# A change to a kernel

A Trainium2 kernel in Tile. Each change is traced through the code before it is run; then its result is given, and at the end why.

## The inputs

From the reference program:

~~~python
D_MODEL = 2048
BATCH = 1
SEQ = 512
DEPTH = 2
N_MIXERS = 2
N_POOL_LAYERS = (DEPTH + 1) // 2
N_ATTN_LAYERS = DEPTH // 2
EPS = 1e-6
POOL_WINDOWS = (2, 4, 8, 16)
N_POOL_GROUPS = 4
POOL_GROUP_DIM = D_MODEL // N_POOL_GROUPS
POOL_IN = 2 * D_MODEL
N_HEADS = 16
HEAD_DIM = D_MODEL // N_HEADS
ATTN_WIDTH = N_HEADS * HEAD_DIM
ROT_DIM = HEAD_DIM // 4
IDX_HEADS = 16
IDX_DIM = 64
IDX_ROT = IDX_DIM // 4
ROPE_THETA = 500000.0
TOP_K_MAX = 256
Q_BLOCK = 128
ATTN_SPLITS = (ATTN_WIDTH, 2 * ATTN_WIDTH, 3 * ATTN_WIDTH, 4 * ATTN_WIDTH,
               4 * ATTN_WIDTH + IDX_HEADS * IDX_DIM,
               4 * ATTN_WIDTH + IDX_HEADS * IDX_DIM + IDX_DIM)
ATTN_IN = 4 * ATTN_WIDTH + IDX_HEADS * IDX_DIM + IDX_DIM + IDX_HEADS
kernel_name = "hybrid_pool_dsa_adaln_trunk"
_drawn_inputs = setup_inputs
def setup_inputs(seed: int = 0) -> dict:
    key = jax.random.key(seed)
    ks = jax.random.split(key, 13)
    D = D_MODEL
    x = jax.random.normal(ks[0], (BATCH, SEQ, D), jnp.float32)
    c = jax.random.normal(ks[1], (BATCH, D), jnp.float32)
    positions = jnp.broadcast_to(jnp.arange(SEQ, dtype=jnp.int32)[None, :], (BATCH, SEQ))
    norm_g = 1.0 + 0.02 * jax.random.normal(ks[2], (DEPTH, D), jnp.float32)
    mod_w = 0.5 * D ** -0.5 * jax.random.normal(ks[3], (DEPTH, D, 3 * D), jnp.float32)
    mod_b = 0.02 * jax.random.normal(ks[4], (DEPTH, 3 * D), jnp.float32)
    pool_w_in = D ** -0.5 * jax.random.normal(ks[5], (N_POOL_LAYERS, D, POOL_IN), jnp.float32)
    pool_w_grp = POOL_GROUP_DIM ** -0.5 * jax.random.normal(
        ks[6], (N_POOL_LAYERS, N_POOL_GROUPS, POOL_GROUP_DIM, POOL_GROUP_DIM), jnp.float32)
    pool_scale = 1.0 + 0.1 * jax.random.normal(ks[7], (N_POOL_LAYERS, D), jnp.float32)
    pool_w_out = D ** -0.5 * jax.random.normal(ks[8], (N_POOL_LAYERS, D, D), jnp.float32)
    attn_w_in = D ** -0.5 * jax.random.normal(ks[9], (N_ATTN_LAYERS, D, ATTN_IN), jnp.float32)
    attn_w_out = ATTN_WIDTH ** -0.5 * jax.random.normal(
        ks[10], (N_ATTN_LAYERS, ATTN_WIDTH, D), jnp.float32)
    final_g = 1.0 + 0.02 * jax.random.normal(ks[11], (D,), jnp.float32)
    return {"x": x, "c": c, "positions": positions, "norm_g": norm_g,
            "mod_w": mod_w, "mod_b": mod_b, "pool_w_in": pool_w_in,
            "pool_w_grp": pool_w_grp, "pool_scale": pool_scale,
            "pool_w_out": pool_w_out, "attn_w_in": attn_w_in,
            "attn_w_out": attn_w_out, "final_g": final_g}
def setup_inputs(seed=0):
    import zlib
    import numpy as np
    out = dict(_drawn_inputs(seed))
    spreads = {}
    factors = {'norm_g': 7.994, 'mod_b': 3.595, 'pool_scale': 3.127, 'final_g': 2.903}
    for name, (base, spread) in spreads.items():
        noise = np.random.default_rng([zlib.crc32(name.encode()), seed]).standard_normal(out[name].shape)
        drawn = base * np.exp(spread * noise) if base else spread * noise
        out[name] = __import__('jax').numpy.asarray(drawn.astype(out[name].dtype))
    for name, factor in factors.items():
        out[name] = (out[name] * factor).astype(out[name].dtype)
    return out
~~~

## The kernel

This version passes the check below.

~~~python
from collections import deque
from contextlib import ExitStack
import concourse.bass as bass
import concourse.tile as tile
from concourse import mybir
from concourse._compat import with_exitstack
from concourse.masks import make_identity
F32 = mybir.dt.float32
F32R = mybir.dt.float32r
I32 = mybir.dt.int32
AF = mybir.ActivationFunctionType
OP = mybir.AluOpType
PSUM = bass.MemoryType.PSUM
DRAM = bass.MemoryType.DRAM
D = 2048
T = 512
KT = D // 128
EPS = 1e-6
HEADS = 16
IHEADS = 16
TOP_K = 128
ATTN_SCALE = 128 ** -0.5
IDX_SCALE = (16 ** -0.5) * (64 ** -0.5)
NEG = -1e30
GONE = -3e38
IW = 368
LOOK = 2
NH0 = 1
NH1 = 1
NH2 = 1
NS = 3.4
NC = 1
TWO_PI = 6.283185307179586
MAGIC = 12582912.0
C1 = 6.28125
C2 = 0.00193500518798828125
C3 = TWO_PI - C1 - C2
FREQ32 = [1.0, 0.44036659598350525, 0.1939227432012558, 0.08539710193872452,
          0.03760603070259094, 0.016560440883040428, 0.007292664609849453,
          0.0032114461064338684, 0.0014142135623842478, 0.0006227724370546639,
          0.00027424818836152554, 0.00012076973507646471, 5.3182957344688475e-05,
          2.34199997066753e-05, 1.0313385246263351e-05, 4.541670477919979e-06]
FREQ16 = [1.0, 0.1939227432012558, 0.03760603070259094, 0.007292664609849453,
          0.0014142135623842478, 0.00027424818836152554, 5.3182957344688475e-05,
          1.0313385246263351e-05]
@with_exitstack
def trunk(ctx, tc, xT, cols, crow, pos, modT, win, wgrp, wout0, widx, wgate, wqkv, wout1, out):
    nc = tc.nc
    mm = nc.tensor.matmul
    cp = ctx.enter_context(tc.tile_pool(name="cp", bufs=1))
    hp = ctx.enter_context(tc.tile_pool(name="hp", bufs=1))
    wp = ctx.enter_context(tc.tile_pool(name="wp", bufs=2))
    tp = ctx.enter_context(tc.tile_pool(name="tp", bufs=1))
    dp = ctx.enter_context(tc.tile_pool(name="dp", bufs=1, space=DRAM))
    ps = ctx.enter_context(tc.tile_pool(name="ps", bufs=1, space=PSUM))
    turn = [0]
    def bank4():
        return ps.tile([128, 512], F32, name="acc", tag="acc", bufs=4)
    def att():
        return ps.tile([128, 512], F32, name="att", tag="att", bufs=3)
    def misc():
        return ps.tile([128, 512], F32, name="misc", tag="misc", bufs=1)
    def bank():
        turn[0] += 1
        return bank4() if turn[0] % 7 < 4 else att()
    def tmp(shape=(128, 528)):
        return tp.tile(list(shape), F32, name="tmp", tag="tmp", bufs=4)
    cl = cp.tile([128, 160], F32, name="cl")
    ng, mb_ = cl[:, 0:32], cl[:, 32:128]
    pscale, fg = cl[:, 128:144], cl[:, 144:160]
    ones = cp.tile([128, 128], F32, name="ones")
    nc.gpsimd.memset(ones, 1.0)
    ident = cp.tile([128, 128], F32, name="ident")
    make_identity(nc, ident)
    b1 = cp.tile([128, 2, KT], F32, name="b1")
    Ac = cp.tile([128, 2, KT], F32, name="Ac")
    Bc = cp.tile([128, 2, KT], F32, name="Bc")
    Gc = cp.tile([128, 2, KT], F32, name="Gc")
    acc = cp.tile([128, T], F32, name="acc")
    rbc = cp.tile([128, T], F32, name="rbc")
    corr = cp.tile([128, 4, 16], F32, name="corr")
    for g in range(4):
        w = 2 << g
        for t in range(w - 1):
            nc.gpsimd.memset(corr[:, g, t:t + 1], w / (t + 1.0))
    bg = deque()
    done = set()
    hot = deque()
    debt = [0.0]
    def step(n=1, nhot=1):
        for _ in range(nhot):
            if hot:
                hot.popleft()()
        debt[0] += n() if callable(n) else n
        while debt[0] >= 1.0:
            debt[0] -= 1.0
            if bg:
                bg.popleft()()
    def drain():
        while hot:
            hot.popleft()()
        while bg:
            bg.popleft()()
    def ensure(label):
        while label not in done:
            bg.popleft()()
    def unit(src, w):
        st = wp.tile([128, 2, w], F32, name="st", tag="st", bufs=3)
        nc.sync.dma_start(st, src)
        wh = wp.tile([128, 2, w], F32R, name="wh", tag="wh", bufs=3)
        nc.scalar.copy(wh, st)
        wl = wp.tile([128, 2, w], F32R, name="wl", tag="wl", bufs=3)
        nc.vector.tensor_tensor(wl, st, wh.bitcast(F32), op=OP.subtract)
        return wh, wl
    groups = [(0, 1), (1, 3), (3, 6), (6, 8)]
    chunks = [0, 1, 4, 2, 5, 3, 6, 7]
    plan = [(win[c, kp], 512) for k0, k1 in groups for c in chunks for kp in range(k0, k1)]
    plan += [(wgrp[g, kp], 512) for g in range(4) for kp in range(2)]
    plan += [(wout0[c, kp], 512) for c in (0, 1, 2, 3, 2, 3) for kp in range(8)]
    plan += [(wgate[0, kp], 512) for kp in range(8)]
    plan += [(widx[0, kp], IW) for kp in range(8)]
    plan += [(widx[c, kp], IW) for c in range(3) for kp in range(8)]
    plan += [(wgate[c, kp], 512) for c in range(4) for kp in range(8)]
    plan += [(wqkv[h, kp], 384) for h in range(HEADS) for kp in range(8)]
    plan += [(wout1[c, kp], 512) for c in (0, 1, 2, 3, 3) for kp in range(8)]
    ready = deque()
    def prefetch(n):
        while plan and len(ready) < n:
            ready.append(unit(*plan.pop(0)))
    def next_unit():
        prefetch(LOOK + 1)
        return ready.popleft()
    def split(hi, lo, src):
        nc.scalar.copy(hi, src)
        nc.vector.tensor_tensor(lo, src, hi.bitcast(F32), op=OP.subtract)
    def gemm_t(kps, rhs, new_bank, evac, t0=0, t1=T, nstep=1, nhot=1, mid={}):
        banks = []
        for n, kp in enumerate(kps):
            wh, wl = next_unit()
            for m in range(4):
                if n == 0:
                    banks.append(new_bank())
                o = banks[m][:, 0:t1 - t0]
                for kk in range(2):
                    rh, rl = rhs(2 * kp + kk)
                    ms = slice(m * 128, m * 128 + 128)
                    first = n == 0 and kk == 0
                    last = n == len(kps) - 1 and kk == 1
                    mm(o, wh[:, kk, ms], rh[:, t0:t1], start=first, stop=False)
                    mm(o, wh[:, kk, ms], rl[:, t0:t1], start=False, stop=False)
                    mm(o, wl[:, kk, ms], rh[:, t0:t1], start=False, stop=last)
                if n == len(kps) - 1:
                    evac(m, o)
            if n in mid:
                mid[n]()
            step(nstep, nhot)
    def gemm_n(w, tts, new_bank, evac, nstep=0, nhot=0, mid={}, w0=None):
        banks = {}
        for kp in range(8):
            wh, wl = next_unit()
            for tt in tts:
                if kp == 0:
                    banks[tt] = new_bank()
                n = w0 if w0 and tt == 0 else w
                o = banks[tt][:, 0:n]
                ts = slice(tt * 128, tt * 128 + 128)
                for kk in range(2):
                    hi, lo = hT[2 * kp + kk]
                    mm(o, hi[:, ts], wh[:, kk, 0:n], start=kp == 0 and kk == 0, stop=False)
                    mm(o, hi[:, ts], wl[:, kk, 0:n], start=False, stop=False)
                    mm(o, lo[:, ts], wh[:, kk, 0:n], start=False, stop=kp == 7 and kk == 1)
                if kp == 7:
                    evac(tt, o)
            if kp in mid:
                mid[kp]()
            step(nstep, nhot)
    def mod_sum(mp, i, row, dst):
        st = mp.tile([128, D], F32, name="ms", tag="ms", bufs=3)
        nc.sync.dma_start(st, modT[i, row])
        nc.vector.scalar_tensor_tensor(st, st, 1.0, cell["cb"], op0=OP.mult, op1=OP.mult, accum_out=dst)
    def mod_shift(mp, i, j):
        def run():
            s = cp.tile([128, 1], F32, name="msum", tag="msum", bufs=4)
            mod_sum(mp, i, j, s)
            nc.vector.tensor_tensor(Bc[:, i, j:j + 1], s, mb_[:, 48 * i + j:48 * i + j + 1], op=OP.add)
        return run
    def mod_scale(mp, i, j, after=None):
        def run():
            s = cp.tile([128, 1], F32, name="msum", tag="msum", bufs=4)
            mod_sum(mp, i, 16 + j, s)
            nc.vector.scalar_tensor_tensor(Ac[:, i, j:j + 1], s, b1[:, i, j:j + 1],
                                           ng[:, 16 * i + j:16 * i + j + 1], op0=OP.add, op1=OP.mult)
            if after:
                after()
        return run
    def mod_gate(mp, i, j):
        def run():
            s = cp.tile([128, 1], F32, name="msum", tag="msum", bufs=4)
            mod_sum(mp, i, 32 + j, s)
            c0 = 48 * i + 32 + j
            nc.vector.tensor_tensor(Gc[:, i, j:j + 1], s, mb_[:, c0:c0 + 1], op=OP.add)
            done.add(("g", i, j))
        return run
    cell = {}
    def cond_rows(pool, rows):
        cr = rows()
        nc.sync.dma_start(cr, crow)
        cb = pool.tile([128, D], F32, name="cb")
        for q in range(4):
            p = bank()
            mm(p, ones[0:1, :], cr[:, 512 * q:512 * q + 512], start=True, stop=True)
            nc.scalar.activation(cb[:, 512 * q:512 * q + 512], p, AF.Silu)
        cell["cb"] = cb
    def norm_r(t0, t1):
        nb = (t1 - t0) // 128
        p = misc()
        for j in range(nb):
            mm(p[:, j:j + 1], acc[:, t0 + j * 128:t0 + j * 128 + 128], ones[:, 0:1], start=True, stop=True)
        s = tp.tile([128, 4, 4], F32, name="nrm", tag="nrm", bufs=2)
        v, r, u, iv = (s[:, a, 0:nb] for a in range(4))
        nc.vector.tensor_scalar(v, p[:, 0:nb], 1.0 / D, EPS, op0=OP.mult, op1=OP.add)
        nc.vector.reciprocal(iv, v)
        nc.scalar.activation(r, iv, AF.Sqrt)
        nc.gpsimd.tensor_tensor(u, r, r, op=OP.mult)
        nc.gpsimd.tensor_tensor(u, u, v, op=OP.mult)
        nc.gpsimd.tensor_scalar(u, u, -0.5, 1.5, op0=OP.mult, op1=OP.add)
        nc.gpsimd.tensor_tensor(r, r, u, op=OP.mult)
        return r
    def norm_b(r, t0, t1):
        p2 = misc()
        for j in range((t1 - t0) // 128):
            nc.tensor.transpose(p2[:, j * 128:j * 128 + 128], r[:, j:j + 1].to_broadcast([128, 128]), ident)
        nc.scalar.copy(rbc[:, t0:t1], p2[:, 0:t1 - t0])
    def add_square(x_ap, t0, t1, first, new=None, to=None):
        a = acc if to is None else to
        if first:
            nc.scalar.activation(a[:, t0:t1], x_ap, AF.Square)
        else:
            sq = new() if new else tmp()
            nc.scalar.activation(sq[:, 0:t1 - t0], x_ap, AF.Square)
            nc.vector.tensor_tensor(a[:, t0:t1], a[:, t0:t1], sq[:, 0:t1 - t0], op=OP.add)
    hT = {}
    def hslots(k):
        return (hp.tile([128, T], F32R, name=f"hi{k}", tag=f"hi{k}"),
                hp.tile([128, T], F32R, name=f"lo{k}", tag=f"lo{k}"))
    def make_h(i, k, x_ap, t0, t1):
        n = t1 - t0
        t = tmp()
        nc.vector.scalar_tensor_tensor(t[:, 0:n], x_ap, Ac[:, i, k:k + 1], rbc[:, t0:t1],
                                       op0=OP.mult, op1=OP.mult)
        if t0 == 0:
            hT[k] = hslots(k)
        hi, lo = hT[k]
        nc.scalar.activation(hi[:, t0:t1], t[:, 0:n], AF.Identity, bias=Bc[:, i, k:k + 1])
        nc.vector.scalar_tensor_tensor(lo[:, t0:t1], t[:, 0:n], Bc[:, i, k:k + 1],
                                       hi[:, t0:t1].bitcast(F32), op0=OP.add, op1=OP.subtract)
    x1d = dp.tile([KT, 128, T], F32, name="x1d")
    x1s = {}
    es = ExitStack()
    pp = es.enter_context(tc.tile_pool(name="pp", bufs=1))
    em = ExitStack()
    ml = em.enter_context(tc.tile_pool(name="ml", bufs=1))
    cond_rows(ml, lambda: ml.tile([1, D], F32, name="cr", tag="ms", bufs=3))
    nc.sync.dma_start(cl, cols)
    for i in range(2):
        nc.vector.tensor_scalar(b1[:, i, :], mb_[:, 48 * i + 16:48 * i + 32], 1.0, None, op0=OP.add)
    mod_scale(ml, 0, 0)()
    acc2 = hp.tile([128, T], F32, name="acc2", tag="lo0")
    xs = []
    for k in range(KT):
        x_t = hp.tile([128, T], F32, name=f"x{k}", tag=f"hi{k}")
        nc.sync.dma_start(x_t, xT[k])
        add_square(x_t, 0, T, k < 2, lambda: hp.tile([128, T], F32, name=f"sq{k}", tag=f"lo{k}"),
                   to=(acc, acc2)[k % 2])
        xs.append(x_t)
    nc.vector.tensor_tensor(acc, acc, acc2, op=OP.add)
    mod_shift(ml, 0, 0)()
    prefetch(1)
    norm_b(norm_r(0, T), 0, T)
    def mk(k):
        return lambda: (make_h(0, k, xs[k], 0, T), done.add(("h", k)))
    mk(0)()
    for k in range(1, KT):
        bg.append(mod_shift(ml, 0, k))
        bg.append(mod_scale(ml, 0, k, after=mk(k)))
    for k in range(KT):
        bg.append(mod_gate(ml, 0, k))
    for k in range(KT):
        bg.append(mod_shift(ml, 1, k))
        bg.append(mod_scale(ml, 1, k))
    def trig(freq, name):
        h = len(freq)
        fr = ml.tile([128, h], F32, name=name + "f")
        for j, f in enumerate(freq):
            nc.gpsimd.memset(fr[:, j:j + 1], f)
        cs = cp.tile([128, 4, 2 * h], F32, name=name + "c")
        sn = cp.tile([128, 4, 2 * h], F32, name=name + "s")
        ang = ml.tile([128, 3, 4, h], F32, name=name + "a")
        a, n, b = ang[:, 0], ang[:, 1], ang[:, 2]
        for tt in range(4):
            nc.vector.tensor_scalar(a[:, tt, :], fr, posf[:, tt:tt + 1], None, op0=OP.mult)
        nc.vector.tensor_scalar(n, a, 1.0 / TWO_PI, MAGIC, op0=OP.mult, op1=OP.add)
        nc.vector.tensor_scalar(n, n, -MAGIC, None, op0=OP.add)
        for cst in (C1, C2, C3):
            nc.vector.scalar_tensor_tensor(a, n, -cst, a, op0=OP.mult, op1=OP.add)
        nc.vector.tensor_scalar(a, a, 3.1415925, -3.1415925, op0=OP.min, op1=OP.max)
        nc.scalar.activation(sn[:, :, h:2 * h], a, AF.Sin)
        nc.vector.tensor_scalar(sn[:, :, 0:h], sn[:, :, h:2 * h], -1.0, None, op0=OP.mult)
        nc.vector.tensor_scalar(n, a, -1.0, None, op0=OP.mult)
        nc.vector.tensor_tensor(b, a, n, op=OP.max)
        nc.vector.tensor_scalar(b, b, -1.0, TWO_PI / 4, op0=OP.mult, op1=OP.add)
        nc.scalar.activation(cs[:, :, 0:h], b, AF.Sin)
        nc.vector.tensor_copy(cs[:, :, h:2 * h], cs[:, :, 0:h])
        return cs, sn
    rot = {}
    posf = cp.tile([128, 4], F32, name="posf")
    def load_pos():
        posi = hp.tile([128, 4], I32, name="posi", tag="lo4")
        nc.sync.dma_start(posi, pos)
        nc.vector.tensor_copy(posf, posi)
    pv, pg = {}, {}
    pace = lambda: 1.0 if ("h", KT - 1) not in done else 0.35
    def pool_item(mt):
        g = mt // 4
        w = 2 << g
        def run():
            v = pv[mt]
            a, src = v, v
            s = 1
            n = 0
            while s < w:
                b = tmp((128, 528))
                lo = 2 * s - 1
                nc.vector.tensor_tensor(b[:, lo:528], a[:, lo:528], a[:, lo - s:528 - s], op=OP.add)
                a = b
                s *= 2
                n += 1
            nc.vector.tensor_tensor(a[:, 16:15 + w], a[:, 16:15 + w], corr[:, g, 0:w - 1], op=OP.mult)
            nc.vector.scalar_tensor_tensor(v[:, 16:528], a[:, 16:528], 1.0 / w, v[:, 16:528],
                                           op0=OP.mult, op1=OP.subtract)
            done.add(("pool", mt))
        return run
    for gi, (k0, k1) in enumerate(groups):
        if gi == 2:
            hot.append(load_pos)
            bg.append(lambda: rot.update(a=trig(FREQ32, "ra")))
            bg.append(lambda: rot.update(i=trig(FREQ16, "ri")))
        for c in chunks:
            def evac(m, o, c=c, gi=gi):
                mt = 4 * c + m
                if c < 4:
                    if gi == 0:
                        pv[mt] = pp.tile([128, 528], F32, name=f"pv{mt}", tag=f"pv{mt}")
                        nc.gpsimd.memset(pv[mt][:, 0:16], 0.0)
                        nc.scalar.copy(pv[mt][:, 16:528], o)
                    else:
                        nc.vector.tensor_tensor(pv[mt][:, 16:528], pv[mt][:, 16:528], o, op=OP.add)
                    if gi == len(groups) - 1:
                        hot.append(pool_item(mt))
                else:
                    mt -= 16
                    if gi == 0:
                        pg[mt] = pp.tile([128, T], F32, name=f"pg{mt}", tag=f"pg{mt}")
                        nc.scalar.copy(pg[mt], o)
                    else:
                        nc.vector.tensor_tensor(pg[mt], pg[mt], o, op=OP.add)
                    if gi == len(groups) - 1:
                        nc.scalar.activation(pg[mt], pg[mt], AF.Silu)
            for k in range(2 * k0, 2 * k1):
                if k:
                    ensure(("h", k))
            gemm_t(range(k0, k1), lambda k: hT[k], bank, evac, nstep=pace)
    yT = {}
    while hot:
        hot.popleft()()
    for g in range(4):
        pooled = {}
        for kk in range(4):
            k = 4 * g + kk
            hi, lo = hslots(k)
            split(hi, lo, pv[k][:, 16:528])
            pooled[kk] = (hi, lo)
        def evac(m, o, g=g):
            mt = 4 * g + m
            y = tmp((128, T))
            nc.vector.scalar_tensor_tensor(y, o, pscale[:, mt:mt + 1], pg[mt], op0=OP.mult, op1=OP.mult)
            yh = pp.tile([128, T], F32R, name=f"yh{mt}", tag=f"pv{mt}")
            yl = pp.tile([128, T], F32R, name=f"yl{mt}", tag=f"pg{mt}")
            split(yh, yl, y)
            yT[mt] = (yh, yl)
        gemm_t(range(2), lambda k: pooled[k], bank, evac, nstep=1)
    def out_evac(i, c, t0, t1, keep):
        def evac(m, o):
            mt = 4 * c + m
            if ("g", i, mt) not in done:
                ensure(("g", i, mt))
            xr = tp.tile([128, T], F32, name="xr", tag="xr", bufs=2)
            n = t1 - t0
            nc.sync.dma_start(xr[:, 0:n], (xT if i == 0 else x1d)[mt][:, t0:t1])
            dst = keep(mt, t0, t1)
            nc.vector.scalar_tensor_tensor(dst, o, Gc[:, i, mt:mt + 1], xr[:, 0:n], op0=OP.mult, op1=OP.add)
            if i == 0:
                nc.sync.dma_start(x1d[mt][:, t0:t1], dst)
            add_square(dst, t0, t1, mt == 0)
            if i == 1:
                nc.scalar.activation(dst, dst, AF.Copy, scale=fg[:, mt:mt + 1])
        return evac
    def keep0(mt, t0, t1):
        if mt < 12:
            return tmp((128, T))[:, 0:t1 - t0]
        if t0 == 0:
            x1s[mt] = xp.tile([128, T], F32, name=f"x1s{mt}", tag=f"x1s{mt}")
        return x1s[mt][:, t0:t1]
    for c in range(2):
        gemm_t(range(8), lambda k: yT[k], bank, out_evac(0, c, 0, T, keep0), nstep=2.0)
    drain()
    em.close()
    xp = es.enter_context(tc.tile_pool(name="xp", bufs=1))
    def h1_item(k, t0, t1):
        def run():
            if k < 12:
                xr = xp.tile([128, 256], F32, name="xh", tag="xh", bufs=8)
                nc.sync.dma_start(xr, x1d[k][:, t0:t1])
                make_h(1, k, xr, t0, t1)
            else:
                make_h(1, k, x1s[k][:, t0:t1], t0, t1)
        return run
    def h1_hooks(t0, t1):
        cell = {}
        def first():
            cell["r"] = norm_r(t0, t1)
        def second():
            norm_b(cell["r"], t0, t1)
            hot.extend(h1_item(k, t0, t1) for k in range(KT))
        return first, second
    a0, b0 = h1_hooks(0, 256)
    a1, b1_ = h1_hooks(256, T)
    for t0, hooks in ((0, {}), (256, {0: a0, 2: b0})):
        for c in (2, 3):
            gemm_t(range(8), lambda k: yT[k], bank, out_evac(0, c, t0, t0 + 256, keep0), t0, t0 + 256,
                   nstep=0, nhot=NH0, mid=hooks if c == 2 else {})
    early, early_g = [], []
    gemm_t(range(8), lambda k: hT[k], bank, lambda m, o: early_g.append((m, o)), 0, 256, nstep=0, nhot=NH1,
           mid={0: a1, 2: b1_})
    gemm_n(IW, (0, 1), bank, lambda tt, o: early.append((tt, o)), nhot=NH2, w0=64)
    while hot:
        hot.popleft()()
    es.close()
    (cosa, sina), (cosi, sini) = rot["a"], rot["i"]
    def rope(pool, tag, x, cs, sn, shape, h):
        bc = lambda t: t[:, :, None, :].to_broadcast(shape[:3] + [t.shape[-1]])
        nel = shape[1] * shape[2]
        t1 = pool.tile([128, nel, 2 * h], F32, name="rt1", tag=tag + "1").rearrange("p (a b) c -> p a b c", a=shape[1])
        t2 = pool.tile([128, nel, 2 * h], F32, name="rt2", tag=tag + "2").rearrange("p (a b) c -> p a b c", a=shape[1])
        nc.vector.tensor_tensor(t1, x, bc(cs), op=OP.mult)
        nc.vector.tensor_tensor(t2[:, :, :, 0:h], x[:, :, :, h:2 * h], bc(sn[:, :, 0:h]), op=OP.mult)
        nc.vector.tensor_tensor(t2[:, :, :, h:2 * h], x[:, :, :, 0:h], bc(sn[:, :, h:2 * h]), op=OP.mult)
        nc.vector.tensor_tensor(x, t1, t2, op=OP.add)
    ac = ctx.enter_context(tc.tile_pool(name="ac", bufs=1))
    dmask = ac.tile([128, 128], F32, name="dmask")
    nc.gpsimd.memset(dmask, 0.0)
    nc.gpsimd.affine_select(out=dmask, in_=dmask, compare_op=OP.is_ge, fill=NEG, base=0,
                            pattern=[[-1, 128]], channel_multiplier=1)
    mbias = [dmask] + [ac.tile([128, (q + 1) * 128], F32, name=f"mbias{q}") for q in range(1, 4)]
    ey = ExitStack()
    yp = ey.enter_context(tc.tile_pool(name="yp", bufs=1))
    es = ExitStack()
    ip = es.enter_context(tc.tile_pool(name="ip", bufs=1))
    inat = ip.tile([128, 4, 3 * IW], F32, name="inat")
    for tt, o in early:
        n = o.shape[-1]
        nc.scalar.copy(inat[:, tt, 0:n], o)
    y = {}
    for m, o in early_g:
        y[m] = yp.tile([128, T], F32, name=f"y{m}")
        nc.scalar.activation(y[m][:, 0:256], o, AF.Silu)
    for c, tts in ((0, (2, 3)), (1, (1, 2, 3)), (2, (1, 2, 3))):
        gemm_n(IW, tts, bank, lambda tt, o, c=c: nc.scalar.copy(inat[:, tt, c * IW:(c + 1) * IW], o))
    ki = inat[:, :, 0:64]
    rope(ip, "rk", inat[:, :, 0:64].rearrange("p t (o d) -> p t o d", o=1)[:, :, :, 0:16], cosi, sini, [128, 4, 1, 16], 8)
    rope(ip, "rq", inat[:, 1:4, 80:1104].rearrange("p t (o d) -> p t o d", o=16)[:, :, :, 0:16],
         cosi[:, 1:4, :], sini[:, 1:4, :], [128, 3, 16, 16], 8)
    ki2 = ip.tile([128, 4, 128], F32, name="ki2")
    for s in range(2):
        nc.vector.tensor_copy(ki2[:, :, 64 * s:64 * s + 64], ki)
    wi = ip.tile([128, 4, 16], F32, name="wi")
    nc.vector.tensor_scalar(wi[:, 1:4, :], inat[:, 1:4, 64:80], IDX_SCALE, None, op0=OP.mult)
    kih = ip.tile([128, T], F32R, name="kih")
    kil = ip.tile([128, T], F32R, name="kil")
    def k_prep():
        p = att()
        for tt in range(4):
            nc.tensor.transpose(p[:, tt * 128:tt * 128 + 128], ki2[:, tt, :], ident)
        split(kih, kil, p)
    score = [None] + [ip.tile([128, (q + 1) * 128], F32, name=f"score{q}") for q in range(1, 4)]
    qs_ = {}
    def q_prep(h):
        p = misc()
        for tt in range(1, 4):
            nc.tensor.transpose(p[:, (tt - 1) * 128:tt * 128], iq2[h][:, tt - 1, :], ident)
        q = ip.tile([128, 384], F32R, name="qi", tag="qi", bufs=2)
        nc.scalar.copy(q, p[:, 0:384])
        nc.vector.tensor_tensor(q[64:128, :], p[64:128, 0:384], q[64:128, :].bitcast(F32), op=OP.subtract)
        qs_[h] = q
    iq2 = {}
    def q_dup(h):
        d = ip.tile([128, 3, 128], F32, name="iq2", tag="iq2", bufs=2)
        src = inat[:, 1:4, 80 + 64 * h:144 + 64 * h]
        nc.gpsimd.tensor_copy(d[:, :, 0:64], src)
        nc.gpsimd.tensor_copy(d[:, :, 64:128], src)
        iq2[h] = d
    def score_item(h):
        def run():
            if h + 2 < IHEADS:
                q_dup(h + 2)
            if h + 1 < IHEADS:
                q_prep(h + 1)
            q = qs_[h]
            for qb in range(1, 4):
                n = (qb + 1) * 128
                o = att()[:, 0:n]
                qs = slice((qb - 1) * 128, qb * 128)
                mm(o, q[:, qs], kih[:, 0:n], start=True, stop=False)
                mm(o, q[:, qs], kil[:, 0:n], start=False, stop=True)
                r = tmp()[:, 0:n]
                nc.scalar.activation(r, o, AF.Relu)
                sc = wi[:, qb, h:h + 1]
                if h == 0:
                    nc.vector.tensor_scalar(score[qb], r, sc, None, op0=OP.mult)
                else:
                    nc.vector.scalar_tensor_tensor(score[qb], r, sc, score[qb], op0=OP.mult, op1=OP.add)
        return run
    q_dup(0)
    q_dup(1)
    hot.append(lambda: (k_prep(), q_prep(0)))
    hot.extend(score_item(h) for h in range(IHEADS))
    def topk_items(qb):
        n = (qb + 1) * 128
        m8 = ip.tile([128, 8], F32, name=f"m8_{qb}")
        s = score[qb]
        def begin():
            nc.gpsimd.affine_select(out=s[:, qb * 128:n], in_=s[:, qb * 128:n], compare_op=OP.is_ge, fill=NEG,
                                    base=0, pattern=[[-1, 128]], channel_multiplier=1)
        def rnd():
            nc.vector.max(m8, s)
            nc.vector.match_replace(s, m8, s, GONE)
        def end():
            nc.vector.tensor_scalar(mbias[qb], s, -2e38, NEG, op0=OP.is_gt, op1=OP.mult)
            done.add(("mask", qb))
        return [begin] + [rnd] * (TOP_K // 8) + [end]
    for qb in range(1, 4):
        bg.extend(topk_items(qb))
    def gate_evac(c, t0):
        def evac(m, o):
            mt = 4 * c + m
            if mt not in y:
                y[mt] = yp.tile([128, T], F32, name=f"y{mt}")
            nc.scalar.activation(y[mt][:, t0:T], o, AF.Silu)
        return evac
    for c in range(4):
        t0 = 256 if c == 0 else 0
        gemm_t(range(8), lambda k: hT[k], bank4, gate_evac(c, t0), t0, T, nstep=NS if c > NC else 0)
    drain()
    es.close()
    es = ExitStack()
    ap = es.enter_context(tc.tile_pool(name="ap", bufs=1))
    def head_items(h, nat):
        x = nat.rearrange("p t (o d) -> p t o d", o=3)
        cell = {}
        items = []
        def prep():
            rope(ap, "rh", x[:, :, 0:2, 0:32], cosa, sina, [128, 4, 2, 32], 16)
            for s, nm in ((0, "q"), (1, "k")):
                p = att()
                for tt in range(4):
                    nc.tensor.transpose(p[:, tt * 128:tt * 128 + 128], x[:, tt, s, :], ident)
                a = ap.tile([128, T], F32R, name=nm + "h", tag=nm + "h", bufs=2)
                b = ap.tile([128, T], F32R, name=nm + "l", tag=nm + "l", bufs=2)
                split(a, b, p)
                cell[nm] = (a, b)
            vh = ap.tile([128, 4, 128], F32R, name="vh", tag="vh", bufs=2)
            vl = ap.tile([128, 4, 128], F32R, name="vl", tag="vl", bufs=2)
            split(vh, vl, x[:, :, 2, :])
            cell["v"] = (vh, vl)
            cell["ph"] = ap.tile([128, 4, T], F32R, name="ph", tag="ph")
            cell["pl"] = ap.tile([128, 4, T], F32R, name="pl", tag="pl")
        items.append(prep)
        def soft(qb):
            def run():
                n = (qb + 1) * 128
                (qh, ql), (kh, kl) = cell["q"], cell["k"]
                o = att()[:, 0:n]
                qs = slice(qb * 128, qb * 128 + 128)
                mm(o, qh[:, qs], kh[:, 0:n], start=True, stop=False)
                mm(o, qh[:, qs], kl[:, 0:n], start=False, stop=False)
                mm(o, ql[:, qs], kh[:, 0:n], start=False, stop=True)
                lg = ap.tile([128, n], F32, name="lg", tag="lg", bufs=3)
                st = ap.tile([128, 4], F32, name="stt", tag="stt", bufs=6)
                nc.vector.tensor_tensor_reduce(out=lg, in0=o, in1=mbias[qb], scale=1.0, scalar=GONE,
                                               op0=OP.add, op1=OP.max, accum_out=st[:, 0:1])
                nc.vector.tensor_scalar(st[:, 1:2], st[:, 0:1], -ATTN_SCALE, None, op0=OP.mult)
                nc.scalar.activation(lg, lg, AF.Exp, scale=ATTN_SCALE, bias=st[:, 1:2], accum_out=st[:, 2:3])
                nc.vector.reciprocal(st[:, 3:4], st[:, 2:3])
                nc.vector.tensor_scalar(lg, lg, st[:, 3:4], None, op0=OP.mult)
                cell["p", qb] = lg
            return run
        def trans(qb):
            def run():
                n = (qb + 1) * 128
                lg = cell["p", qb]
                p = att()
                for sb in range(qb + 1):
                    nc.tensor.transpose(p[:, sb * 128:sb * 128 + 128], lg[:, sb * 128:sb * 128 + 128], ident)
                qs = slice(qb * 128, qb * 128 + 128)
                split(cell["ph"][:, 0:qb + 1, qs], cell["pl"][:, 0:qb + 1, qs],
                      p[:, 0:n].rearrange("p (a b) -> p a b", b=128))
            return run
        def pvs():
            o = misc()
            vh, vl = cell["v"]
            ph, pl = cell["ph"], cell["pl"]
            for sb in range(4):
                r = slice(sb * 128, T)
                mm(o[:, r], vh[:, sb, :], ph[:, sb, r], start=sb == 0, stop=False)
                mm(o[:, r], vh[:, sb, :], pl[:, sb, r], start=False, stop=False)
                mm(o[:, r], vl[:, sb, :], ph[:, sb, r], start=False, stop=sb == 3)
            nc.vector.tensor_tensor(y[h], o, y[h], op=OP.mult)
        items += [soft(0), soft(1), lambda: (soft(2)(), trans(0)()), lambda: (soft(3)(), trans(1)()),
                  trans(2), trans(3), pvs]
        return items
    for h in range(HEADS):
        nat = ap.tile([128, 4, 384], F32, name="nat", tag="nat", bufs=1)
        gemm_n(384, (0, 1, 2, 3), bank4,
               lambda tt, o, nat=nat: nc.scalar.copy(nat[:, tt, :], o), nstep=1)
        drain()
        bg.extend(head_items(h, nat))
    yT = {}
    def y_split(k):
        yT[k] = hslots(k)
        split(yT[k][0], yT[k][1], y[k])
    for k in range(KT - 1):
        y_split(k)
    bg.append(lambda: y_split(KT - 1))
    early = []
    gemm_t(range(8), lambda k: yT[k], bank4, lambda m, o: early.append((m, o)), nstep=2)
    drain()
    es.close()
    ey.close()
    es = ExitStack()
    op_ = es.enter_context(tc.tile_pool(name="op", bufs=1))
    x2 = [op_.tile([128, T], F32, name=f"x2_{k}") for k in range(KT)]
    def keep1(mt, t0, t1):
        return x2[mt][:, t0:t1]
    bg.append(lambda: cond_rows(op_, lambda: op_.tile([1, D], F32, name="cr", tag="ms", bufs=3)))
    for k in range(4):
        bg.append(mod_gate(op_, 1, k))
    for m, o in early:
        nc.scalar.copy(x2[m], o)
        bg.append(lambda m=m: out_evac(1, 0, 0, T, keep1)(m, x2[m]))
    for k in range(4, KT):
        bg.append(mod_gate(op_, 1, k))
    for c in range(1, 3):
        gemm_t(range(8), lambda k: yT[k], bank, out_evac(1, c, 0, T, keep1), nstep=1)
    fin = {}
    def fin_r(t0):
        fin[t0] = norm_r(t0, t0 + 256)
    def fin_item(t0, tt, hf):
        def run():
            r = fin[t0]
            f = op_.tile([128, 1024], F32, name="fin", tag="fin", bufs=3)
            c0 = t0 + tt * 128
            for q in range(2):
                p = bank()
                for kk in range(4):
                    k = 8 * hf + 4 * q + kk
                    nc.tensor.transpose(p[:, kk * 128:kk * 128 + 128], x2[k][:, c0:c0 + 128], ident)
                dst = f[:, q * 512:q * 512 + 512]
                if q == 0:
                    nc.scalar.activation(dst, p, AF.Copy, scale=r[:, tt:tt + 1])
                else:
                    nc.vector.tensor_scalar(dst, p, r[:, tt:tt + 1], None, op0=OP.mult)
            nc.sync.dma_start(out[c0:c0 + 128, hf * 1024:hf * 1024 + 1024], f)
        return run
    def fin_items(t0):
        return [fin_item(t0, tt, hf) for tt in range(2) for hf in range(2)]
    gemm_t(range(8), lambda k: yT[k], bank, out_evac(1, 3, 0, 256, keep1), 0, 256, nstep=0)
    gemm_t(range(8), lambda k: yT[k], bank, out_evac(1, 3, 256, T, keep1), 256, T, nstep=0,
           mid={0: lambda: fin_r(0), 2: lambda: hot.extend(fin_items(0))})
    fin_r(256)
    hot.extend(fin_items(256))
    drain()
    es.close()
def kernel(x, c, positions, norm_g, mod_w, mod_b, pool_w_in, pool_w_grp, pool_scale, pool_w_out,
           attn_w_in, attn_w_out, final_g):
    import numpy as np
    import concourse.bacc as bacc
    from concourse.bass_utils import run_bass_kernel_spmd
    A = lambda a: np.asarray(a)
    x, c, positions, norm_g, mod_w, mod_b = map(A, (x, c, positions, norm_g, mod_w, mod_b))
    pool_w_in, pool_w_grp, pool_scale, pool_w_out = map(A, (pool_w_in, pool_w_grp, pool_scale, pool_w_out))
    attn_w_in, attn_w_out, final_g = map(A, (attn_w_in, attn_w_out, final_g))
    def col(v):
        return v.reshape(-1, 128).T
    def units(w, cw):
        k, n = w.shape
        return w.reshape(k // 256, 2, 128, n // cw, cw).transpose(3, 0, 2, 1, 4)
    wa = attn_w_in[0]
    qkv = wa[:, :6144].reshape(8, 2, 128, 3, 16, 128).transpose(4, 0, 2, 1, 3, 5)
    widx = np.concatenate([wa[:, 9216:9296], wa[:, 8192:9216]], axis=1)
    ins = {
        "xT": x[0].T.reshape(16, 128, 512),
        "cols": np.concatenate([col(norm_g), col(mod_b), col(pool_scale[0]), col(final_g)], axis=1),
        "crow": c,
        "pos": positions[0].reshape(4, 128).T,
        "modT": mod_w.transpose(0, 2, 1).reshape(2, 48, 128, 2048),
        "win": units(pool_w_in[0], 512),
        "wgrp": np.stack([units(pool_w_grp[0, g], 512)[0] for g in range(4)]),
        "wout0": units(pool_w_out[0], 512),
        "widx": units(widx, IW),
        "wgate": units(wa[:, 6144:8192], 512),
        "wqkv": qkv.reshape(16, 8, 128, 2, 384),
        "wout1": units(attn_w_out[0], 512),
    }
    ins = {k: np.ascontiguousarray(v) for k, v in ins.items()}
    nc = bacc.Bacc("TRN2", target_bir_lowering=False, num_devices=1,
                   dynamic_dma_scratch_size=1024)
    aps = {k: nc.dram_tensor(k, v.shape, mybir.dt.from_np(v.dtype), kind="ExternalInput").ap()
           for k, v in ins.items()}
    o = nc.dram_tensor("out", (T, D), F32, kind="ExternalOutput").ap()
    with tile.TileContext(nc) as tc:
        trunk(tc, **aps, out=o)
    r = run_bass_kernel_spmd(nc, [ins], core_ids=[0]).results[0]["out"]
    return r.reshape(1, T, D)
~~~

## The check

Each version is built for the chip and then run in the instruction-level simulator with its race detector on. The run must end, and the outputs must be finite and agree with the reference within bounds. A version can fail by a data race, a semaphore race, a deadlock, NaN or inf, wrong values, a read of memory that it has not written, or a refusal by the build. The simulator fills memory that was never written with NaN and refuses most reads of bytes that still belong to an earlier tile. Tile gives a tile its slot at its first write; tiles of one tag take their slots in the order in which the code first writes them, while other ready work may be reordered; a deadlock over slots is found when the kernel is built. The race detector takes semaphore waits and drains, with what follows from them, as order. Queue order serves between TensorE's matmuls and transposes, except in the row-tile case below; on another engine it does not order a compute instruction's write after an earlier compute instruction's read, whatever the distance. It also counts as data races, when nothing orders them, two engines on one PSUM bank and 32-partition quadrant, reads included; two matmuls from different row tiles of one tiling mode into one bank and quadrant; and two Pool instructions in which different Q7 cores both read or both write the same 16 partitions, the cores being counted from each operand's start partition. A wait on an engine's compute instruction covers its earlier compute instructions. Most reads of SBUF or PSUM bytes last written under another tensor's name are refused, padding included.

## Change 1, to the kernel above

~~~diff
--- before.py
+++ after.py
@@ -474,17 +474,8 @@
     for m, o in early_g:
         y[m] = yp.tile([128, T], F32, name=f"y{m}")
         nc.scalar.activation(y[m][:, 0:256], o, AF.Silu)
-    for c, tts in ((0, (2, 3)), (1, (1, 2, 3)), (2, (1, 2, 3))):
-        gemm_n(IW, tts, bank, lambda tt, o, c=c: nc.scalar.copy(inat[:, tt, c * IW:(c + 1) * IW], o))
-    ki = inat[:, :, 0:64]
-    rope(ip, "rk", inat[:, :, 0:64].rearrange("p t (o d) -> p t o d", o=1)[:, :, :, 0:16], cosi, sini, [128, 4, 1, 16], 8)
-    rope(ip, "rq", inat[:, 1:4, 80:1104].rearrange("p t (o d) -> p t o d", o=16)[:, :, :, 0:16],
-         cosi[:, 1:4, :], sini[:, 1:4, :], [128, 3, 16, 16], 8)
     ki2 = ip.tile([128, 4, 128], F32, name="ki2")
-    for s in range(2):
-        nc.vector.tensor_copy(ki2[:, :, 64 * s:64 * s + 64], ki)
     wi = ip.tile([128, 4, 16], F32, name="wi")
-    nc.vector.tensor_scalar(wi[:, 1:4, :], inat[:, 1:4, 64:80], IDX_SCALE, None, op0=OP.mult)
     kih = ip.tile([128, T], F32R, name="kih")
     kil = ip.tile([128, T], F32R, name="kil")
     def k_prep():
@@ -492,6 +483,19 @@
         for tt in range(4):
             nc.tensor.transpose(p[:, tt * 128:tt * 128 + 128], ki2[:, tt, :], ident)
         split(kih, kil, p)
+    for c, tts in ((0, (2, 3)), (1, (1, 2, 3)), (2, (1, 2, 3))):
+        gemm_n(IW, tts, bank4, lambda tt, o, c=c: nc.scalar.copy(inat[:, tt, c * IW:(c + 1) * IW], o),
+               mid={3: k_prep} if c == 1 else {})
+        if c == 0:
+            ki = inat[:, :, 0:64]
+            rope(ip, "rk", ki.rearrange("p t (o d) -> p t o d", o=1)[:, :, :, 0:16], cosi, sini, [128, 4, 1, 16], 8)
+            for s in range(2):
+                nc.vector.tensor_copy(ki2[:, :, 64 * s:64 * s + 64], ki)
+            nc.vector.tensor_scalar(wi[:, 1:4, :], inat[:, 1:4, 64:80], IDX_SCALE, None, op0=OP.mult)
+        else:
+            a, n = ((0, 10), (10, 6))[c - 1]
+            rope(ip, "rq", inat[:, 1:4, 80 + 64 * a:80 + 64 * (a + n)].rearrange("p t (o d) -> p t o d", o=n)[:, :, :, 0:16],
+                 cosi[:, 1:4, :], sini[:, 1:4, :], [128, 3, n, 16], 8)
     score = [None] + [ip.tile([128, (q + 1) * 128], F32, name=f"score{q}") for q in range(1, 4)]
     qs_ = {}
     def q_prep(h):
@@ -532,7 +536,7 @@
         return run
     q_dup(0)
     q_dup(1)
-    hot.append(lambda: (k_prep(), q_prep(0)))
+    hot.append(lambda: q_prep(0))
     hot.extend(score_item(h) for h in range(IHEADS))
     def topk_items(qb):
         n = (qb + 1) * 128
~~~

### Trace

1. The hunks in order.
 - Hunk 1 removes the index GEMMs (`bank`), both ropes, the `ki2` copies and the `wi` scaling from before `k_prep`. The `ki2` and `wi` tiles stay.
 - Hunk 2 puts the GEMM loop after `k_prep`. `bank` becomes `bank4` (tag acc, 4 slots), and `mid={3: k_prep}` at c == 1 takes one tile of tag att. The key rope, `ki2` and `wi` come after c == 0. The query rope becomes two ropes, of 10 heads and of 6 heads, through tags rq1 and rq2. The names `a`, `n` and `ki` are set in the loop.
 - Hunk 3 makes the first hot item `q_prep(0)` alone.
 - One implicit effect exists: `bank()` increments `turn[0]` and `bank4()` does not, so the counter moves.

2. Are the columns written before the early key rope? `widx` holds keys in 0:64, weights in 64:80 and head h at 80+64h. The `early` copies write tt 0 columns 0:64 (`w0=64`) and tt 1 columns 0:368. The c == 0 GEMM writes tt 2 and 3 columns 0:368. The key rope reads 0:16 of all four tiles, the copies read 0:64, and `wi` reads 64:80 of tiles 1 to 3. Every byte has its writer, under the name `inat`, earlier in the code.

3. Query rope at c == 1: a=0, n=10 gives columns 80:720, while columns up to 736 are written for tiles 1 to 3 (tile 1 columns 80:368 by `early`). At c == 2: a=10, n=6 gives 720:1104, and the writes reach 1104. Head 10's rotated part, 720:736, is touched only by the second rope. Heads 0 to 9 and 10 to 15 are each roped once. The c == 2 evacuations write 736:1104, disjoint from what the first rope wrote.

4. Shapes: nel is 30 and then 18, with `a=shape[1]` = 3, so b = 10 and 6. The broadcasts `[128, 3, n] + [16]`, or 8 for the halves, match x. Tiles under rq1/rq2 shrink from 48*16 to at most 30*16 elements, so the space does not grow. The second rope writes all of t1 and both halves of t2 before it reads them. All operands are SBUF fp32 from partition 0, legal on the Vector engine.

5. `k_prep` at kp == 3 of c == 1: `ki2` had both halves written after c == 0, after the rope. The transposes go to an att bank, while the open accumulation groups sit in three acc banks. The Trainium skill's PSUM page limits the clearing of bits to the bank being written, so the open sums survive. The att tiles of `early_g` have their Silus earlier in the code, so a slot comes free. `split(kih, kil, p)` comes before every score matmul.

6. acc slots in this phase: 2, 3 and 3 tiles, each batch evacuated at kp == 7 before the next batch's first write. At most four are live, so no wait here depends on a later instruction. The names `a` and `n` are not free variables of any later closure; the functions that use them bind their own.

7. Does the moved counter matter? Count `bank()` calls up to `early`: cond_rows 4, the groups 4*8*4 = 128 (132), wgrp 16 (148), wout0 c 0,1 8 (156), c 2,3 in two halves 16 (172), `early_g` 4 (176), `early` 2 (178). The passing code then made 2+3+3 = 8 more, reaching 186. The changed code stays at 178. The gate, the heads and the first wout1 GEMM use `bank4`, and the attention items use `att` and `misc`, so the counter next moves at the tail's c = 1 GEMM.

8. Run the tail with 178. `gemm_t` for c = 1 takes all four banks in its n = 0 trip: turns 179, 180, 181, 182. Modulo 7 (175 = 25*7) these are 4, 5, 6, 0. By `turn[0] % 7 < 4` the first three are att and the last is acc. All three att slots are now held by accumulations that end at n = 7, and their only readers are the evacuations.

9. After n = 0, `step(1, 1)` adds 1 to `debt`, so the first bg item runs: `cond_rows(op_, ...)`. It takes turns 183, 184, 185, 186, modulo 7 being 1, 2, 3, 4: acc, acc, acc, att. The three acc tiles fit beside 182. Turn 186 is a fourth att tile under `bufs=3`. Its matmul (q = 3) needs a slot that 179, 180 or 181 holds.

10. Could reordering rescue it, with the c = 1 matmuls running ahead and their banks evacuated first? The evacuation `out_evac(1, 1, ...)` for m = 0 is `nc.vector.scalar_tensor_tensor(dst, o, Gc[:, i, mt:mt + 1], ...)` with mt = 4. `Gc[:, 1, 4]` comes from `mod_gate(op_, 1, 4)`, and `mod_sum` there reads all of `cell["cb"]`, the q = 3 quarter included. That quarter is written by the Silu that reads turn 186. Hence slot for 186 → release of an att tile → evacuation of mt 4, 5 or 6 → Gc → cb → turn 186. The cycle closes through data, whichever of the three would be freed, and no schedule breaks it. First writes within a tag follow code order, so 186 cannot come ahead of 179 to 181.

11. Does the same count pass for the old code? From 186: 187, 188, 189, 190 modulo 7 are 5, 6, 0, 1: att, att, acc, acc. cond_rows takes 191 to 194: 2, 3, 4, 5, which is acc, acc, att, att. Two att are held, 193 takes the third slot, its Silu frees it, and 194 follows. acc holds four at most. This is consistent with a passing kernel and confirms that the shift by eight makes the difference.

12. Weighing: the visible rewrite is sound in data, columns, shapes and banks. The side effect on `turn` produces a slot cycle in the tail, certain on every schedule, and found while the kernel is built, ahead of any simulated value. The forecast is a deadlock over the att slots between `cond_rows` and the c = 1 output GEMM.

Verdict before the run: it deadlocks (chance of passing: 4 in 100).

### Result

The version deadlocked.

~~~text
DeadlockException: Deadlock detected!
Tile xr_14389 (needed by I-14390, InstDMACopy from kernel.py::399) is waiting for a slot of tag 'xr' (without tag= or offset=, a tile's tag is its name) of pool 'tp' (bufs=2); all of that tag's slots are held by xr_14335, xr_14370.
Tile ms_14266 (needed by I-14267, InstDMACopy from kernel.py::179) is waiting for a slot of tag 'ms' (without tag= or offset=, a tile's tag is its name) of pool 'op' (bufs=3); all of that tag's slots are held by cr_14150, ms_14196, ms_14231.
Tile att_14162 (needed by I-14163, InstMatmult from kernel.py::211) is waiting for a slot of tag 'att' (without tag= or offset=, a tile's tag is its name) of pool 'ps' (bufs=3); all of that tag's slots are held by att_14122, att_14129, att_14136.
Tile wh_14515 (needed by I-14516, InstTensorCopy from kernel.py::111) is waiting for a slot of tag 'wh' (without tag= or offset=, a tile's tag is its name) of pool 'wp' (bufs=3); all of that tag's slots are held by wh_14342, wh_14379, wh_14476.
Tile st_14618 (needed by I-14619, InstDMACopy from kernel.py::109) is waiting for a slot of tag 'st' (without tag= or offset=, a tile's tag is its name) of pool 'wp' (bufs=3); all of that tag's slots are held by st_14513, st_14548, st_14583.
If the tiles on a line above must be live at the same time, raise bufs= for their tag or give some of them another tag.
  line 734, in kernel: with tile.TileContext(nc) as tc:
~~~

## Trying a fix

Steps 7 to 10 found this. `att_14162`, the `cond_rows` matmul's tile, is turn 186; its holders `att_14122`, `att_14129`, `att_14136` are turns 179 to 181; the other lines likely follow. The repair can give the tail's `cond_rows` a bank no open GEMM holds: `misc`, whatever the counter.

~~~diff
--- before.py
+++ after.py
@@ -203,10 +203,10 @@
         return run
     cell = {}
-    def cond_rows(pool, rows):
+    def cond_rows(pool, rows, new_bank=bank):
         cr = rows()
         nc.sync.dma_start(cr, crow)
         cb = pool.tile([128, D], F32, name="cb")
         for q in range(4):
-            p = bank()
+            p = new_bank()
             mm(p, ones[0:1, :], cr[:, 512 * q:512 * q + 512], start=True, stop=True)
             nc.scalar.activation(cb[:, 512 * q:512 * q + 512], p, AF.Silu)
@@ -656,5 +656,5 @@
     def keep1(mt, t0, t1):
         return x2[mt][:, t0:t1]
-    bg.append(lambda: cond_rows(op_, lambda: op_.tile([1, D], F32, name="cr", tag="ms", bufs=3)))
+    bg.append(lambda: cond_rows(op_, lambda: op_.tile([1, D], F32, name="cr", tag="ms", bufs=3), misc))
     for k in range(4):
         bg.append(mod_gate(op_, 1, k))
~~~

Each `misc` tile is freed by its own Silu, so `cb` no longer waits for an evacuation. The counter moves again: c = 2 takes turns 183 to 186, the c = 3 halves 187 to 194, and the final transposes start at 195. Recounted in code order, no tag exceeds three att or four acc tiles, and `fin_r` uses `misc` only later. The remaining risk is a fault in the moved index phase that the build had hidden. Chance of passing: 91 in 100.

The patched version passed the check.

The run confirms that the cycle is gone and that the index phase with `bank4` and the early `k_prep` passes; the patched version was not run on a chip. The patch cures the fault for the check and adds no explicit wait. The four quarters in `cond_rows` now share the one `misc` bank, so each later quarter's matmul waits for the Silu of the quarter before. No run tested another tag for all four. The head's call still takes `bank`, where no GEMM is open.

## Why change 1 failed

A tile must not ask for a slot of a tag whose slots are all held by tiles that can be released only after that tile has been used. The rule follows from `bufs=3` and from the data path to the evacuation. Before the change only the count protected the tail: at 186 the modulo left one att slot free for `cond_rows`, and nothing in the tail's own lines secured that.

On a chip. The build stops while the instructions are being ordered, so no program exists and nothing reaches a chip.

The trace in hindsight. Steps 7 to 10 decided the case and hold on recount: the count of 178, the three att banks held by c = 1, the fourth att request, and the path through `Gc` and `cb`. Step 11 explains why the original passed from 186. The patched version still enters the tail at 178 and passes, so the count alone is not the fault; it became one only because `cond_rows` drew from the same tags as the open GEMM. That version keeps the moved ropes, the `wi` scaling, `k_prep` at kp == 3 and the `bank4` index GEMMs, so its pass supports steps 2 to 6.

To carry over. When a change swaps one allocator for another that skips a shared rotation counter, recount the counter at every later user, and check that no later batch holds all slots of a tag while a tile its own evacuation depends on asks for that tag.
